# A change to a kernel

A Trainium2 kernel in raw Bass. Each change is traced through the code before it is run; then its result is given, and at the end why.

## The inputs

From the reference program:

~~~python
D_MODEL = 1024
BATCH = 1
SEQ = 512
DEPTH = 2
N_MIXERS = 2
N_LAYERS_A = (DEPTH + N_MIXERS - 1) // N_MIXERS
N_LAYERS_B = DEPTH // N_MIXERS
D_FF = 2816
FFN_RESIDUAL_SCALE = 0.5
N_SUBLAYER_NORMS = 6
SGU_DIM = 2 * D_MODEL
SGU_GROUPS = 8
SGU_GROUP_DIM = SGU_DIM // SGU_GROUPS
CHUNK = 128
CONV_DIM = D_MODEL
CONV_WIDTH = 31
EPS = 1e-6
kernel_name = "hybrid_sgu_conformer_conv_macaron"
_drawn_inputs = setup_inputs
def setup_inputs(seed: int = 0) -> dict:
    key = jax.random.key(seed)
    ks = jax.random.split(key, 18)
    f32 = jnp.float32
    nrm = lambda k, shape, scale: (jax.random.normal(k, shape, f32) * scale).astype(f32)
    x = jax.random.normal(ks[0], (BATCH, SEQ, D_MODEL), f32)
    norm_g = 1.0 + nrm(ks[1], (DEPTH, N_SUBLAYER_NORMS, D_MODEL), 0.05)
    ff_w_gate = nrm(ks[2], (DEPTH, 2, D_MODEL, D_FF), D_MODEL ** -0.5)
    ff_w_up = nrm(ks[3], (DEPTH, 2, D_MODEL, D_FF), D_MODEL ** -0.5)
    ff_w_down = nrm(ks[4], (DEPTH, 2, D_FF, D_MODEL), D_FF ** -0.5)
    sgu_w_in = nrm(ks[5], (N_LAYERS_A, D_MODEL, 2 * SGU_DIM), D_MODEL ** -0.5)
    sgu_ln_g = 1.0 + nrm(ks[6], (N_LAYERS_A, SGU_DIM), 0.05)
    sgu_ln_b = nrm(ks[7], (N_LAYERS_A, SGU_DIM), 0.02)
    sgu_w_spatial = nrm(ks[8], (N_LAYERS_A, SGU_GROUPS, CHUNK, CHUNK), CHUNK ** -0.5)
    sgu_b_spatial = 1.0 + nrm(ks[9], (N_LAYERS_A, SGU_GROUPS, CHUNK), 0.1)
    sgu_w_out = nrm(ks[10], (N_LAYERS_A, SGU_DIM, D_MODEL), SGU_DIM ** -0.5)
    conv_w_pw1 = nrm(ks[11], (N_LAYERS_B, D_MODEL, 2 * CONV_DIM), D_MODEL ** -0.5)
    conv_w_dw = nrm(ks[12], (N_LAYERS_B, CONV_WIDTH, CONV_DIM), CONV_WIDTH ** -0.5)
    conv_b_dw = nrm(ks[13], (N_LAYERS_B, CONV_DIM), 0.02)
    conv_ln_g = 1.0 + nrm(ks[14], (N_LAYERS_B, CONV_DIM), 0.05)
    conv_ln_b = nrm(ks[15], (N_LAYERS_B, CONV_DIM), 0.02)
    conv_w_pw2 = nrm(ks[16], (N_LAYERS_B, CONV_DIM, D_MODEL), CONV_DIM ** -0.5)
    return {
        "x": x, "norm_g": norm_g,
        "ff_w_gate": ff_w_gate, "ff_w_up": ff_w_up, "ff_w_down": ff_w_down,
        "sgu_w_in": sgu_w_in, "sgu_ln_g": sgu_ln_g, "sgu_ln_b": sgu_ln_b,
        "sgu_w_spatial": sgu_w_spatial, "sgu_b_spatial": sgu_b_spatial, "sgu_w_out": sgu_w_out,
        "conv_w_pw1": conv_w_pw1, "conv_w_dw": conv_w_dw, "conv_b_dw": conv_b_dw,
        "conv_ln_g": conv_ln_g, "conv_ln_b": conv_ln_b, "conv_w_pw2": conv_w_pw2,
    }
def setup_inputs(seed=0):
    import zlib
    import numpy as np
    out = dict(_drawn_inputs(seed))
    spreads = {}
    factors = {'sgu_ln_b': 6.467, 'conv_ln_b': 5.229}
    for name, (base, spread) in spreads.items():
        noise = np.random.default_rng([zlib.crc32(name.encode()), seed]).standard_normal(out[name].shape)
        drawn = base * np.exp(spread * noise) if base else spread * noise
        out[name] = __import__('jax').numpy.asarray(drawn.astype(out[name].dtype))
    for name, factor in factors.items():
        out[name] = (out[name] * factor).astype(out[name].dtype)
    return out
~~~

## The kernel

This version passes the check below. Parts that the changes do not touch are left out, as marked.

~~~python
from contextlib import ExitStack
import numpy as np
import concourse.bass as bass
from concourse import mybir
F32 = mybir.dt.float32
F32R = mybir.dt.float32r
ACT = mybir.ActivationFunctionType
ALU = mybir.AluOpType
P = 128
D_MODEL = 1024
T = 512
KT = D_MODEL // P
# ... lines 13 to 18 left out
GT = ST // GROUPS
GD = GT * P
CHUNK = 128
NC = T // CHUNK
TAPS = 31
PAD = TAPS - 1
X_TILES = 2
# ... lines 26 to 35 stand in the diff
DOWN = FH * P
PIECES = 4
PIECE = BLOCK // PIECES
O_NORM = 0
O_SGU_G = O_NORM + N_NORMS * KT
O_SGU_B = O_SGU_G + ST
# ... lines 42 to 45 left out
N_PARAM = O_DW + KT * TAPS
SUBLAYERS = [("ffn", 0, 1, 0), ("sgu", 2, 3, 0), ("ffn", 4, 5, 1),
# ... lines 48 to 53 left out
def plan(n_sub):
    phases, s0, in0, act0, prod0 = [], 0, 0, 0, 0
    for q, (kind, *_rest) in enumerate(SUBLAYERS[:n_sub]):
# ... lines 57 to 74 left out
def build_trunk(nc, x_in, params, sgu_spatial, sgu_bias, ffn_in_w, ffn_out_w, sgu_in_w, sgu_out_w,
                conv_in_w, conv_out_w, out, n_sub=len(SUBLAYERS)):
    phases = plan(n_sub)
    n_steps = phases[-1].s0 + phases[-1].steps
    with ExitStack() as ctx:
        base = -(-nc.sbuf_base // 64) * 64
        cursor = [base]
        def region(nbytes):
            at = cursor[0]
# ... lines 84 to 88 left out
        def sem(name):
            return ctx.enter_context(nc.semaphore(name))
# ... lines 91 to 110 left out
        conv_y = sb("conv_y", [P, KT, T], at=mid + 8192)
        conv_hi = sb("conv_hi", [P, KT, T], F32R, at=mid + 24576)
        pad_hi = sb("pad_hi", [P, 2, PAD + T], F32R, at=mid + 24576)
        pad_lo = sb("pad_lo", [P, 2, PAD + T], F32R, at=mid + 32768)
        conv_lo = sb("conv_lo", [P, KT, T], F32R, at=mid + 40960)
# ... lines 116 to 119 left out
        sq_sum = sb("sq_sum", [P, T], at=mid + 86016)
# ... lines 121 to 124 left out
        first = sb("first", [P, 2, T])
        second = sb("second", [P, 2, T])
        sq = sb("sq", [P, 2, T])
        acc = sb("acc", [P, T])
# ... lines 129 to 132 left out
        neg_c = diag[:].rearrange("p c n -> p (c n)")
        ident = sb("ident", [P, P])
        ones = sb("ones", [P, P])
# ... lines 136 to 149 left out
        bank = [ctx.enter_context(nc.psum_tensor(f"bank{i}", [P, T], F32)) for i in range(8)]
        IN_BANKS = [(0, 1), (2, 3)]
        FIRST_BANKS = [(4, 5), (2, 3)]
        OUT_BANKS = (4, 5)
        STAT, CAST = 6, 7
        MIX_BANKS = (6, 7)
        EVEN, ODD = 6, 7
        TAP_BANKS = (4, 5)
        LN_SUM, LN_CAST = 0, 1
        LN_PART, LN_STAT = 2, 3
        CONV_OUT_BANKS = (4, 5, 6, 7, 0, 1, 2, 3)
# ... lines 161 to 182 left out
        step_used = sem("step_used")
        proj_ready = sem("proj_ready")
        scaled = sem("scaled")
        act_done = sem("act_done")
# ... lines 187 to 189 left out
        half_step = sem("half_step")
# ... lines 191 to 193 left out
        stat_part_ready = sem("stat_part_ready")
        stat_ready = sem("stat_ready")
# ... lines 196 to 222 left out
        conv_in_ready = sem("conv_in_ready")
# ... lines 224 to 229 left out
        conv_part = sem("conv_part")
# ... lines 231 to 235 left out
        neg_c_ready = sem("neg_c_ready")
        shifted = sem("shifted")
        conv_sq = sem("conv_sq")
        conv_sq_free = sem("conv_sq_free")
        ln_part = sem("ln_part")
        ln_part_read = sem("ln_part_read")
        ln_stat = sem("ln_stat")
# ... lines 243 to 254 left out
        def _(sp):
            for ph in phases:
# ... lines 257 to 267 left out
                if ph.kind == "v":
# ... lines 269 to 271 left out
                    sp.wait_ge(step_used, ph.s0)
# ... lines 273 to 284 left out
        def _(pool):
            pool.memset(eps[:], EPS).then_inc(const_ready, 1)
            pool.memset(ones[:], 1.0).then_inc(const_ready, 1)
# ... lines 288 to 291 left out
            if n_sub > 1:
# ... lines 293 to 296 left out
                for g in range(GROUPS):
                    for c in range(NC):
                        pool.tensor_scalar(v_tok[:, g, c, :], v_tok[:, g, c, :], v_inv[:, c, :], v_off[:, c, :],
                                           ALU.mult, ALU.add).then_inc(v_normed, 1)
            if n_sub > CONV_SUB:
                adds = len(POOL_TAPS) - 1
                def statistics(t):
                    pool.wait_ge(conv_sq, t + 1)
                    if t == 1:
                        pool.tensor_tensor(acc[:], conv_y[:, 0, :], conv_y[:, 1, :], ALU.add).then_inc(conv_sq_free, 1)
                        pool.tensor_tensor(sq_sum[:], sq[:, 0, :], sq[:, 1, :], ALU.add).then_inc(conv_sq_free, 1)
                    elif t > 1:
                        pool.wait_ge(conv_sq_free, 2 * t + 2)
                        pool.tensor_tensor(acc[:], acc[:], conv_y[:, t, :], ALU.add).then_inc(conv_sq_free, 1)
                        pool.tensor_tensor(sq_sum[:], sq_sum[:], sq[:, t % 2, :], ALU.add).then_inc(conv_sq_free, 1)
# ... lines 312 to 331 stand in the diff
            for i in range(KT // X_TILES):
                tiles = slice(i * X_TILES, (i + 1) * X_TILES)
                act.dma_start(x_fm[:, tiles, :], x_in[:, tiles, :]).then_inc(x_loaded[i], 16)
            def settle():
                act.wait_ge(param_loaded, 16)
            def split_hi(s_static, i, stride, p, cols):
# ... lines 338 to 340 left out
                if s_static >= 2 or not isinstance(i, int):
                    act.wait_ge(step_used, s_static - 1 + stride * i)
                act.activation(w_hi[:, p, 0:cols], w_raw[:, p, 0:cols], ACT.Copy).then_inc(hi_done, 1)
            def hi_of_piece(s, j):
                at = slice(j * PIECE, (j + 1) * PIECE)
                act.activation(w_hi[:, s % 2, at], w_raw[:, s % 2, at],
                               ACT.Copy).then_inc(hi_piece if j < PIECES - 1 else hi_done, 1)
            def root_of(n):
                act.wait_ge(ms_ready, n + 1)
                act.activation(root[:], stat[:, 0:NC], ACT.Sqrt).then_inc(root_ready, 1)
            def diagonal(i, p, n, part):
                dst, w, j = (tap_hi, tap_lo)[part], (dwh, dwl)[part], PE_TAPS[n]
                act.activation(dst[:, p, n, :], ident[:], ACT.Identity,
                               scale=w[:, i, p, j:j + 1]).then_inc(diag_built, 1)
            def prepare_x(q, s0):
# ... lines 356 to 364 left out
                for k in range(KT):
# ... lines 366 to 376 left out
                    act.activation(sq[:, k % 2, :], x_fm[:, k, :], ACT.Square).then_inc(sq_ready, 1)
# ... lines 378 to 391 left out
                act.wait_ge(step_used, s0 + 2)
# ... lines 393 to 395 left out
                act.activation(rms_inv[:], bank[CAST][:], ACT.Copy).then_inc(rms_ready, 1)
            def evacuate(d_sq, e_static, e_dyn, n, dst, src):
                act.wait_ge(acc_done, 8 * n + e_static + e_dyn)
                act.activation(sq[:, d_sq, :], src, ACT.Square).then_inc(sq_ready, 1)
# ... lines 400 to 405 left out
            for ph in phases:
# ... lines 407 to 439 left out
                elif kind == "v":
# ... lines 441 to 450 left out
                    def body(i, peeled):
                        for p in range(2):
                            for j, buf in enumerate((first, second)):
                                act.wait_ge(scaled, 2 * ph.in0 + 2 * p + j + 1 + 4 * i)
                                act.activation(buf[:, p, :], buf[:, p, :], ACT.Gelu_apprx_tanh).then_inc(act_done, 1)
# ... lines 456 to 472 left out
                elif kind == "u":
                    vt = v_tok[:].rearrange("p (i t) c d -> p i t c d", t=2)
                    gt = gated[:].rearrange("p (i g) h t n -> p i g h t n", g=2)
                    def body(i):
                        for p in range(2):
                            if p or not isinstance(i, int):
                                act.wait_ge(mix_ready, p + 2 * i)
                            act.wait_ge(v_normed, NC * (p + 1) + 2 * NC * i)
                            settle()
                            act.activation(vs_hi[:], vt[:, i, p], ACT.Copy).then_inc(vs_hi_ready, 1)
                            for j, buf in enumerate((first, second)):
                                act.wait_ge(scaled, 2 * ph.in0 + 2 * p + j + 1 + 4 * i)
                                act.activation(buf[:, p, :], buf[:, p, :], ACT.Gelu_apprx_tanh).then_inc(act_done, 1)
                            split_hi(s0 + 2 + p, i, 2, p, ph.cols)
                            for j, buf in enumerate((first, second)):
                                act.wait_ge(prod_ready, ph.prod0 + 2 * p + j + 1 + 4 * i)
                                settle()
# ... lines 490 to 493 left out
                elif kind == "sgu_out":
                    n = post_norm(q)
                    def body(i, last):
                        for d in range(2):
                            act.wait_ge(step_used, s0 + d + 1 + 2 * i)
                            evacuate(d, d, 2 * i, n, y_p[:, i, d, :], bank[OUT_BANKS[d]][:])
# ... lines 500 to 504 left out
                elif kind == "conv_in":
                    adds = len(POOL_TAPS) - 1
                    assert 2 * adds % PRODUCTS == 0
                    def products(i, p, ns, last=False):
                        later = not isinstance(i, int) or i > 0
                        for n in ns:
                            if 0 < n <= len(PE_TAPS) and not last:
                                for part in range(2):
                                    diagonal(i + p, 1 - p, n - 1, part)
                            j = POOL_TAPS[n]
                            if n == 0:
                                if later:
                                    act.wait_ge(conv_part, 3 * (p - 1) + 6 * i)
                                    settle()
# ... lines 519 to 522 left out
                            m = p * adds + n - 1
                            if later or m >= PRODUCTS:
                                act.wait_ge(pool_sum, m - PRODUCTS + 1 + 2 * adds * i)
                                settle()
                            act.activation(tap_product[:, m % PRODUCTS, :], conv_pad[:, p, j:j + T],
                                           ACT.Identity, scale=dw[:, i, p, j:j + 1]).then_inc(product_ready, 1)
# ... lines 529 to 536 stand in the diff
                                settle()
                            act.activation(pad_hi[:, p, :], conv_pad[:, p, :], ACT.Copy).then_inc(pad_hi_ready, 1)
                            products(i, p, range(SPLIT_AFTER), last and p)
# ... lines 540 to 551 stand in the diff
                    act.activation(neg_c[:], bank[TAP_BANKS[0]][:], ACT.Copy, scale=-1.0 / P).then_inc(neg_c_ready, 1)
                    with pairs(act, 1, n_pairs - 1) as i:
                        body(i)
# ... lines 555 to 561 stand in the diff
                    act.activation(root[:], stat[:, 0:NC], ACT.Sqrt, scale=1.0 / D_MODEL, bias=eps[:, 0:1]).then_inc(ln_root, 1)
                    act.preload_act_table(ACT.Silu)
                    for k in range(KT):
                        act.wait_ge(conv_scaled, k + 1)
                        act.activation(conv_y[:, k, :], conv_y[:, k, :], ACT.Silu, scale=cln_g[:, k:k + 1],
                                       bias=cln_b[:, k:k + 1]).then_inc(prod_ready, 1)
                        act.wait_ge(prod_ready, ph.prod0 + k + 1)
                        act.activation(conv_hi[:, k, :], conv_y[:, k, :], ACT.Copy).then_inc(prod_hi, 1)
                elif kind == "conv_out":
                    n = post_norm(q)
                    def body(i, cols):
                        for p in range(2):
                            for d in range(2):
                                if d == 0:
                                    act.wait_ge(half_step, p + 1 + 2 * i)
                                else:
                                    act.wait_ge(step_used, s0 + p + 1 + 2 * i)
                                evacuate(d, 2 * p + d, 4 * i, n,
                                         y_out[:].rearrange("p (i t) n -> p i t n", t=4)[:, i, 2 * p + d, :],
                                         bank[CONV_OUT_BANKS[4 * i + 2 * p + d]][:])
# ... lines 582 to 588 left out
        def _(dve):
# ... lines 590 to 595 left out
            def lo_of_piece(q, s0, m, j):
# ... lines 597 to 601 left out
                at, slot = slice(j * PIECE, (j + 1) * PIECE), m % 2
                dve.tensor_tensor(w_lo[:, slot, at], w_raw[:, slot, at], w_hi[:, slot, at].bitcast(F32),
                                  ALU.subtract).then_inc(lo_piece if j < PIECES - 1 else split_done, 1)
            def clear_acc(n):
                dve.memset(acc[:], 0.0).then_inc(acc_done, 1)
            def add_sq(n, e_static, e_dyn, slot):
                dve.wait_ge(sq_ready, 8 * n + e_static + 1 + e_dyn)
                dve.wait_ge(acc_done, 8 * n + e_static + 1 + e_dyn)
                dve.tensor_tensor(acc[:], acc[:], sq[:, slot, :], ALU.add).then_inc(acc_done, 1)
            def columns(b, lo, hi):
                return bank[b][:, lo:hi].rearrange("p (c o) -> p c o", o=1)
            def inverse_root(n):
                dve.wait_ge(stat_part_ready, n + 1)
                dve.tensor_scalar(stat_part[:, 0:NC], columns(CAST, 0, NC), 1.0 / D_MODEL, EPS,
                                  ALU.mult, ALU.add).then_inc(part_ready, 1)
                dve.wait_ge(part_ready, n + 1)
                dve.wait_ge(stat_ready, n + 1)
                dve.scalar_tensor_tensor(out=stat[:, 0:NC], in0=columns(STAT, 0, NC), scalar=1.0 / D_MODEL,
                                         in1=stat_part[:, 0:NC], op0=ALU.mult, op1=ALU.add).then_inc(ms_ready, 1)
# ... lines 621 to 624 left out
            def diagonal(signal):
                dve.tensor_tensor(diag[:], ident[:].rearrange("p (o n) -> p o n", o=1).broadcast_to([P, NC, P]),
                                  inv[:].broadcast_to([P, NC, P]), ALU.mult).then_inc(signal, 1)
# ... lines 628 to 684 left out
            for ph in phases:
# ... lines 686 to 721 left out
                elif kind == "v":
# ... lines 723 to 726 left out
                    def stats(src, dst, t_static, i):
                        dve.wait_ge(v_copied, 2 * t_static + 2 + 4 * i)
                        for c in range(NC):
                            ins = dve.bn_stats(out=dst[:, c, :], in_=src[:, c, :])
# ... lines 731 to 748 left out
                    for c in range(NC):
                        ins = dve.bn_aggr(out=v_mv[:, c, :], in_=v_stats[:, c, :, :].rearrange("p g s -> p (g s)"))
                    ins.then_inc(v_ln, 1)
                    dve.wait_ge(v_ln, 1)
                    dve.tensor_scalar(v_var[:], v_mv[:, :, 1:2], EPS, None, ALU.add).then_inc(v_ln, 1)
# ... lines 754 to 758 left out
                elif kind == "u":
# ... lines 760 to 765 left out
                    def body(i):
                        for p in range(2):
# ... lines 768 to 770 left out
                            for j in range(GT):
                                dve.scalar_tensor_tensor(out=shift[:, j, :], in0=rs[:, i, p, :],
                                                         scalar=sgu_b[:, i, p, j:j + 1], in1=bs[:, i, p, :],
                                                         op0=ALU.mult, op1=ALU.add).then_inc(shift_ready, 1)
# ... lines 775 to 779 left out
                            for j in range(GT):
                                dve.scalar_tensor_tensor(
# ... lines 782 to 785 left out
                                    op0=ALU.mult, op1=ALU.add).then_inc(mixed_ready, 1)
                            for j, buf in enumerate((first, second)):
                                dve.wait_ge(act_done, ph.act0 + 2 * p + j + 1 + 4 * i)
# ... lines 789 to 791 left out
                            for j, buf in enumerate((first, second)):
# ... lines 793 to 809 left out
                elif kind == "conv_in":
                    cy = conv_y[:].rearrange("p (i t) n -> p i t n", t=2)
                    dve.memset(conv_pad[:, :, 0:PAD], 0.0).then_inc(pad_zeroed, 1)
                    dve.wait_ge(pad_zeroed, 1)
                    n_dve, n_products = len(DVE_TAPS), len(POOL_TAPS)
                    def put_together(y, p, t, i):
                        dve.wait_ge(tap_done, n_dve * (t + 1) + 2 * n_dve * i)
                        dve.wait_ge(pool_sum, (n_products - 1) * (t + 1) + 2 * (n_products - 1) * i)
                        dve.tensor_tensor(y, bank[EVEN][:], pool_acc[:, p, :], ALU.add).then_inc(conv_part, 1)
                        dve.wait_ge(conv_part, 3 * t + 1 + 6 * i)
                        dve.tensor_tensor(y, bank[ODD][:], y, ALU.add).then_inc(conv_part, 1)
                        dve.wait_ge(conv_part, 3 * t + 2 + 6 * i)
                        dve.wait_ge(pe_taps, t + 1 + 2 * i)
                        dve.tensor_tensor(y, bank[TAP_BANKS[p]][:], y, ALU.add).then_inc(conv_part, 1)
                    def body(i, banks):
                        later = not isinstance(i, int)
                        for p in range(2):
# ... lines 827 to 832 stand in the diff
                            dve.tensor_tensor(conv_pad[:, p, PAD:], first[:, p, :], second[:, p, :],
                                              ALU.mult).then_inc(conv_in_ready, 1)
                            if p:
                                put_together(cy[:, i, 0, :], 0, 0, i)
                            elif later:
                                put_together(cy[:, i - 1, 1, :], 1, -1, i)
# ... lines 839 to 842 left out
                            for n, j in enumerate(DVE_TAPS):
                                if later and n == SPLIT_AFTER:
                                    split_lo(s0 + 2 + p, i, 2, p, ph.cols)
                                dst, src, w = bank[(EVEN, ODD)[n % 2]][:], conv_pad[:, p, j:j + T], dw[:, i, p, j:j + 1]
                                if n >= 2:
                                    dve.wait_ge(tap_done, n_dve * p + n - 1 + 2 * n_dve * i)
                                if n >= 2 or (n == 0 and later):
                                    if n == 0:
                                        dve.wait_ge(neg_c_ready, 1)
                                    ins = dve.scalar_tensor_tensor(out=dst, in0=src, scalar=w, in1=dst if n else neg_c[:],
                                                                   op0=ALU.mult, op1=ALU.add)
                                else:
                                    ins = dve.tensor_scalar(dst, src, w, None, ALU.mult)
                                ins.then_inc(tap_done, 1)
# ... lines 857 to 859 left out
                    put_together(cy[:, n_pairs - 1, 1, :], 1, ph.steps - 1, 0)
                    dve.wait_ge(ln_part, 1)
                    dve.tensor_scalar(stat_part[:], columns(LN_PART, 0, 2 * NC), 1.0, None, ALU.mult).then_inc(ln_part_read, 1)
                    def centre(k):
                        dve.scalar_tensor_tensor(out=conv_y[:, k, :], in0=bank[LN_SUM][:], scalar=-1.0 / D_MODEL,
                                                 in1=conv_y[:, k, :], op0=ALU.mult, op1=ALU.add).then_inc(centred, 1)
                    dve.wait_ge(ln_part_read, 1)
                    dve.wait_ge(ln_stat, 1)
                    dve.tensor_tensor(stat[:], columns(LN_STAT, 0, 2 * NC), stat_part[:], ALU.add).then_inc(ln_step, 1)
                    dve.wait_ge(ln_step, 1)
                    dve.scalar_tensor_tensor(out=stat_part[:, 0:NC], in0=stat[:, 0:NC], scalar=-1.0 / D_MODEL,
                                             in1=stat[:, 0:NC], op0=ALU.mult, op1=ALU.mult).then_inc(ln_step, 1)
                    dve.wait_ge(ln_step, 2)
                    dve.tensor_tensor(stat[:, 0:NC], stat[:, NC:2 * NC], stat_part[:, 0:NC], ALU.add).then_inc(ln_step, 1)
# ... lines 874 to 881 left out
                    for k in range(KT + 2):
                        if k < KT:
                            dve.wait_ge(centred, k + 1)
                            dve.tensor_tensor(conv_y[:, k, :], conv_y[:, k, :], bank[LN_CAST][:],
# ... lines 886 to 888 left out
                        if k >= 2:
                            dve.wait_ge(prod_hi, ph.prod0 + k - 1)
                            dve.tensor_tensor(conv_lo[:, k - 2, :], conv_y[:, k - 2, :],
                                              conv_hi[:, k - 2, :].bitcast(F32), ALU.subtract).then_inc(prod_lo, 1)
# ... lines 893 to 903 left out
                    residual_and_prepare(q, q + 1 if q + 1 < n_sub else None, s0 + ph.steps)
        @block.tensor
        def _(pe):
            def product(dst, slot, col, x_h, x_l, start, stop):
                w_h, w_l = w_hi[:, slot, col:col + P], w_lo[:, slot, col:col + P]
# ... lines 909 to 926 stand in the diff
            def broadcast_norm(n):
                pe.wait_ge(diag_ready, n + 1)
                broadcast(CAST, cast_ready)
            def first_steps(ph):
                q, n, s0 = ph.sub, pre_norm(ph.sub), ph.s0
                pe.wait_ge(split_done, s0 + 1)
                spots = [(t, j, bank[FIRST_BANKS[t][j]][:]) for t in range(2) for j in range(2)]
                for k in range(KT):
# ... lines 935 to 947 left out
                    for t, j, dst in spots:
                        col = (2 * k + j) * P
                        ins = pe.matmul(dst, w_hi[:, t, col:col + P], xn_lo[:, k, :], start=False, stop=(k == KT - 1))
                        if k == KT - 1:
                            ins.then_inc(step_used if j else proj_ready, 1)
                    if k % 2 and k < KT - 1:
                        ins.then_inc(cols_used, 1)
            def third_step_first_tile(ph):
                for k in range(KT):
# ... lines 957 to 960 left out
                    ins = product(bank[IN_BANKS[0][0]][:], 0, 2 * k * P, xn_hi[:, k, :], xn_lo[:, k, :],
# ... lines 962 to 964 left out
                ins.then_inc(proj_ready, 1)
            def in_tile(p, j):
                for k in range(KT):
                    ins = product(bank[IN_BANKS[p][j]][:], p, (2 * k + j) * P, xn_hi[:, k, :], xn_lo[:, k, :],
                                  k == 0, k == KT - 1)
                ins.then_inc(step_used if j else proj_ready, 1)
            def in_step(p):
                in_tile(p, 0)
                in_tile(p, 1)
            pe.wait_ge(const_ready, 4)
            for ph in phases:
# ... lines 976 to 978 left out
                def begin(i, p, second_pair):
                    if second_pair and p == 0:
# ... lines 981 to 983 left out
                    pe.wait_ge(scaled, 2 * ph.in0 + 2 * p - 2 + 4 * i)
                    in_tile(p, 0)
                def in_pair(i, second_pair):
                    for p in range(2):
                        begin(i, p, second_pair)
                        in_tile(p, 1)
# ... lines 990 to 993 left out
                if kind == "conv_in":
                    def taps(i, p, t_static):
                        pe.wait_ge(diag_built, 2 * len(PE_TAPS) * (t_static + 1) + 4 * len(PE_TAPS) * i)
                        pe.wait_ge(pad_ready, t_static + 1 + 2 * i)
                        if t_static >= 2 or not isinstance(i, int):
                            pe.wait_ge(conv_part, 3 * (t_static - 1) + 6 * i)
                        for n, j in enumerate(PE_TAPS):
                            dst, x_h, x_l = bank[TAP_BANKS[p]][:], pad_hi[:, p, j:j + T], pad_lo[:, p, j:j + T]
                            pe.matmul(dst, tap_hi[:, p, n, :], x_h, start=(n == 0), stop=False)
                            pe.matmul(dst, tap_hi[:, p, n, :], x_l, start=False, stop=False)
                            ins = pe.matmul(dst, tap_lo[:, p, n, :], x_h, start=False, stop=(n == len(PE_TAPS) - 1))
                        ins.then_inc(pe_taps, 1)
                    def conv_pair(i, second_pair):
                        for p in range(2):
                            begin(i, p, second_pair)
# ... lines 1009 to 1036 stand in the diff
                if kind == "ffn_out":
                    def body(i, last):
                        for d in range(2):
                            pe.wait_ge(out_bank_free, ph.out0 + d + 1 + 2 * i)
                            for half in range(2):
                                pe.wait_ge(split_done, s0 + 2 * d + half + 1 + 4 * i)
                                pe.wait_ge(prod_lo, ph.prod0 + FH * (half + 1))
                                for kk in range(FH):
                                    k = half * FH + kk
                                    ins = product(bank[OUT_BANKS[d]][:], half, kk * P, h_hi[:, k, :], h_lo[:, k, :],
                                                  k == 0, k == FT - 1)
                                ins.then_inc(step_used, 1)
# ... lines 1049 to 1053 left out
                if kind == "v":
                    def turn(i, p, t_static):
                        for j, buf in enumerate((first, second)):
                            pe.wait_ge(act_done, ph.act0 + 2 * t_static + j + 1 + 4 * i)
                            if not isinstance(i, int) or i or t_static:
                                pe.wait_ge(v_copied, 2 * t_static + j - 1 + 4 * i)
                            for c in range(NC):
                                ins = pe.transpose(bank[MIX_BANKS[j]][:, c * P:(c + 1) * P],
                                                   buf[:, p, c * P:(c + 1) * P], ident[:])
                            ins.then_inc(v_turned, 1)
                    def v_pair(i, second_pair):
                        for p in range(2):
                            begin(i, p, second_pair)
                            in_tile(p, 1)
                            if p:
                                turn(i, 0, 0)
                            elif second_pair:
# ... lines 1071 to 1078 left out
                    for j in range(2):
                        ins = pe.matmul(bank[OUT_BANKS[j]][:], ones[:],
                                        ws_raw[:, 4 * j:4 * j + 4, :].rearrange("p g t -> p (g t)"), start=True, stop=True)
                    ins.then_inc(rowsum_mm, 1)
                    turn(0, 1, 2 * n_pairs - 1)
                if kind == "u":
                    wsh = ws_hi[:].rearrange("p (i g) t -> p i g t", g=2)
                    wsl = ws_lo[:].rearrange("p (i g) t -> p i g t", g=2)
                    with pairs(pe, 0, n_pairs) as i:
                        for p in range(2):
                            pe.wait_ge(split_done, s0 + p + 1 + 2 * i)
                            pe.wait_ge(scaled, 2 * ph.in0 + 2 * p - 2 + 4 * i)
# ... lines 1091 to 1096 left out
                            for j in range(GT):
                                for c in range(NC):
                                    dst = bank[MIX_BANKS[j]][:, c * CHUNK:(c + 1) * CHUNK]
# ... lines 1100 to 1102 left out
                                    ins = pe.matmul(dst, v_l, wsh[:, i, p, :], start=False, stop=True)
                            ins.then_inc(mix_ready, 1)
                if kind == "sgu_out":
                    def body(i, last):
                        for d in range(2):
                            pe.wait_ge(out_bank_free, ph.out0 + d + 1 + 2 * i)
                            pe.wait_ge(split_done, s0 + d + 1 + 2 * i)
                            for k in range(ST):
                                if k in (0, ST - 4, ST - 2):
                                    pe.wait_ge(prod_lo, ph.prod0 + (ST - 4 if k == 0 else k + 2))
                                ins = product(bank[OUT_BANKS[d]][:], d, k * P, gated[:, k // GT, 0, k % GT, :],
                                              gated[:, k // GT, 1, k % GT, :], k == 0, k == ST - 1)
                                if last and d == 1 and k == ST // 2:
                                    sum_of_acc(post_norm(q))
                            ins.then_inc(step_used, 1)
                    with pairs(pe, 0, n_pairs - 1) as i:
# ... lines 1119 to 1140 stand in the diff
def kernel(x, norm_g, ff_w_gate, ff_w_up, ff_w_down, sgu_w_in, sgu_ln_g, sgu_ln_b, sgu_w_spatial, sgu_b_spatial,
           sgu_w_out, conv_w_pw1, conv_w_dw, conv_b_dw, conv_ln_g, conv_ln_b, conv_w_pw2, _n_sub=len(SUBLAYERS)):
    import concourse.bacc as bacc
    from concourse.bass_utils import run_bass_kernel_spmd
    f = lambda a: np.asarray(a)
    feature = lambda a, tiles: f(a).reshape(tiles, P).T
    def in_blocks(parts, pairs_of_tiles):
        tiled = [f(w).reshape(KT, P, -1, P) for w in parts]
        return np.stack([np.stack([tiled[w][:, :, t, :] for w, t in step], axis=1).transpose(2, 0, 1, 3).reshape(P, BLOCK)
                         for step in pairs_of_tiles])
    gate, up = f(ff_w_gate).reshape(4, D_MODEL, D_FF), f(ff_w_up).reshape(4, D_MODEL, D_FF)
    down = f(ff_w_down).reshape(4, 2, FH, P, KT, P)
    arrays = {
        "x_in": f(x).reshape(T, KT, P).transpose(2, 1, 0),
        "params": np.concatenate(
            [f(norm_g).reshape(N_NORMS, KT, P).transpose(2, 0, 1).reshape(P, N_NORMS * KT),
             feature(sgu_ln_g, ST), feature(sgu_ln_b, ST), feature(conv_b_dw, KT), feature(conv_ln_g, KT),
             feature(conv_ln_b, KT),
             f(conv_w_dw).reshape(TAPS, KT, P).transpose(2, 1, 0).reshape(P, KT * TAPS)], axis=1),
        "sgu_spatial": f(sgu_w_spatial).reshape(GROUPS, CHUNK, CHUNK).transpose(2, 0, 1),
        "sgu_bias": f(sgu_b_spatial).reshape(GROUPS, CHUNK),
        "ffn_in_w": np.stack([in_blocks((gate[q], up[q]), [((0, t), (1, t)) for t in range(FT)]) for q in range(4)]),
        "ffn_out_w": down.transpose(0, 4, 1, 3, 2, 5).reshape(4, 2 * KT, P, DOWN),
# ... lines 1164 to 1170 stand in the diff
    arrays = {name: np.ascontiguousarray(a) for name, a in arrays.items()}
    args = {name: nc.dram_tensor(name, a.shape, mybir.dt.from_np(a.dtype), kind="ExternalInput").ap()
            for name, a in arrays.items()}
    out = nc.dram_tensor("out", (P, KT, T), F32, kind="ExternalOutput").ap()
    build_trunk(nc, out=out, n_sub=_n_sub, **args)
    r = run_bass_kernel_spmd(nc, [arrays], core_ids=[0])
    return np.ascontiguousarray(np.asarray(r.results[0]["out"]).transpose(2, 1, 0)).reshape(1, T, D_MODEL)
~~~

## The check

Each version is built for the chip and then run in the instruction-level simulator with its race detector on. The run must end, and the outputs must be finite and agree with the reference within bounds. A version can fail by a data race, a semaphore race, a deadlock, NaN or inf, wrong values, a read of memory that it has not written, or a refusal by the build. The simulator fills memory that was never written with NaN and refuses most reads of bytes that still belong to an earlier tile.

## Change 1, to the kernel above

~~~diff
--- before.py
+++ after.py
@@ -26,10 +26,10 @@
 BROADCAST_AT = 1
 IN_FUNCTION = {"ffn": ACT.Silu, "sgu": ACT.Gelu_apprx_tanh, "conv": ACT.Sigmoid}
 PE_TAPS = range(0, 8)
-POOL_TAPS = range(8, 19)
-DVE_TAPS = range(19, TAPS)
-PRODUCTS = 4
-SPLIT_AFTER = 4
+POOL_TAPS = range(8, 18)
+DVE_TAPS = range(18, TAPS)
+PRODUCTS = 3
+SPLIT_AFTER = 2
 EPS = 1e-6
 N_NORMS = 12
 BLOCK = 2 * KT * P
@@ -312,20 +312,19 @@
                 pool.wait_ge(product_ready, 1)
                 pool.memset(sq_sum[:], 0.0).then_inc(conv_sq_free, 4)
                 for t in range(KT):
+                    if t == 2:
+                        pool.wait_ge(neg_c_ready, 1)
+                        for k in range(2):
+                            pool.wait_ge(conv_part, 3 * (k + 1))
+                            pool.tensor_tensor(conv_y[:, k, :], conv_y[:, k, :], neg_c[:], ALU.add).then_inc(shifted, 1)
+                    if t >= 3:
+                        statistics(t - 2)
                     for n in range(adds):
                         pool.wait_ge(product_ready, t * (adds + 1) + n + 2)
                         if t or n:
                             pool.wait_ge(pool_sum, t * adds + n)
                         pool.tensor_tensor(pool_acc[:, t % 2, :], pool_acc[:, t % 2, :],
                                            tap_product[:, (t * adds + n) % PRODUCTS, :], ALU.add).then_inc(pool_sum, 1)
-                    if t == 2:
-                        pool.wait_ge(neg_c_ready, 1)
-                        pool.wait_ge(conv_part, 6)
-                        for k in range(2):
-                            pool.tensor_tensor(conv_y[:, k, :], conv_y[:, k, :], neg_c[:], ALU.add).then_inc(shifted, 1)
-                    if t >= 3:
-                        statistics(t - 2)
-                statistics(KT - 2)
         @block.scalar
         def _(act):
             act.dma_start(par[:], params).then_inc(param_loaded, 16)
@@ -529,8 +528,14 @@
                     def body(i, last=False):
                         later = not isinstance(i, int) or last
                         for p in range(2):
-                            act.wait_ge(scaled, 2 * ph.in0 + 2 * p + 2 + 4 * i)
-                            act.activation(second[:, p, :], second[:, p, :], ACT.Sigmoid).then_inc(act_done, 1)
+                            if later:
+                                act.wait_ge(shifted, p + 1)
+                                act.wait_ge(conv_part, 3 * (p - 1) + 6 * i)
+                                act.wait_ge(conv_sq_free, 4 * i + 2 * p - 2)
+                                settle()
+                                act.activation(sq[:, p, :], cy[:, i - 1, p, :], ACT.Square).then_inc(conv_sq, 1)
+                            act.wait_ge(scaled, 2 * ph.in0 + 2 * p + 1 + 4 * i)
+                            act.activation(first[:, p, :], first[:, p, :], ACT.Sigmoid).then_inc(act_done, 1)
                             act.wait_ge(conv_in_ready, p + 1 + 2 * i)
                             if later or p:
                                 act.wait_ge(pe_taps, p + 2 * i)
@@ -540,12 +545,6 @@
                             if later:
                                 split_hi(s0 + 2 + p, i, 2, p, ph.cols)
                             products(i, p, range(SPLIT_AFTER, len(POOL_TAPS)), last and p)
-                            if later:
-                                act.wait_ge(shifted, p + 1)
-                                act.wait_ge(conv_part, 3 * (p - 1) + 6 * i)
-                                act.wait_ge(conv_sq_free, 4 * i + 2 * p - 2)
-                                settle()
-                                act.activation(sq[:, p, :], cy[:, i - 1, p, :], ACT.Square).then_inc(conv_sq, 1)
                     cy = conv_y[:].rearrange("p (i t) n -> p i t n", t=2)
                     body(0)
                     act.wait_ge(c_ready, 1)
@@ -555,7 +554,7 @@
                     body(n_pairs - 1, True)
                     for k in (KT - 2, KT - 1):
                         act.wait_ge(conv_part, 3 * (k + 1))
-                        act.wait_ge(conv_sq_free, 2 * k + 2)
+                        act.wait_ge(conv_sq_free, 2 * k + (2 if k < KT - 1 else 0))
                         act.activation(sq[:, k % 2, :], conv_y[:, k, :], ACT.Square).then_inc(conv_sq, 1)
                     act.preload_act_table(ACT.Sqrt)
                     act.wait_ge(ln_step, 3)
@@ -827,6 +826,7 @@
                             scale_banks(ph, i, p, banks, 0)
                             scale_banks(ph, i, p, banks, 1)
                             dve.wait_ge(act_done, ph.act0 + p + 1 + 2 * i)
+                            dve.wait_ge(scaled, 2 * ph.in0 + 2 * p + 2 + 4 * i)
                             if later:
                                 dve.wait_ge(pe_taps, p - 1 + 2 * i)
                                 dve.wait_ge(product_ready, n_products * (p - 1) + 2 * n_products * i)
@@ -909,18 +909,19 @@
                 pe.matmul(dst, w_h, x_h, start=start, stop=False)
                 pe.matmul(dst, w_h, x_l, start=False, stop=False)
                 return pe.matmul(dst, w_l, x_h, start=False, stop=stop)
-            def column_sums(b, at, part, signal):
+            def column_sums(b, at, parts, signal):
                 for c in range(NC):
-                    ins = pe.matmul(bank[b][:, at + c:at + c + 1], part[:, c * P:(c + 1) * P], ones[:, 0:1],
-                                    start=True, stop=True)
+                    for j, part in enumerate(parts):
+                        ins = pe.matmul(bank[b][:, at + c:at + c + 1], part[:, c * P:(c + 1) * P], ones[:, 0:1],
+                                        start=(j == 0), stop=(j == len(parts) - 1))
                 if signal:
                     ins.then_inc(signal, 1)
             def sum_of_acc(n):
                 pe.wait_ge(acc_done, 8 * n + 8)
-                column_sums(CAST, 0, acc, stat_part_ready)
+                column_sums(CAST, 0, (acc[:],), stat_part_ready)
             def sum_of_last(n):
                 pe.wait_ge(sq_ready, 8 * n + 8)
-                column_sums(STAT, 0, sq[:, 1, :], stat_ready)
+                column_sums(STAT, 0, (sq[:, 1, :],), stat_ready)
             def broadcast(b, signal):
                 pe.matmul(bank[b][:], ones[:], diag[:].rearrange("p c n -> p (c n)"), start=True,
                           stop=True).then_inc(signal, 1)
@@ -1009,28 +1010,30 @@
                             if second_pair and p == 0:
                                 taps(0, 0, 0)
                             elif second_pair:
-                                taps(0, 0, 2)
-                            else:
-                                taps(i, 1 - p, p - 1)
-                            in_tile(p, 1)
-                            if second_pair and p == 0:
                                 pe.wait_ge(conv_part, 3)
                                 pe.matmul(bank[TAP_BANKS[0]][:], ones[:], conv_y[:, 0, :], start=True,
                                           stop=True).then_inc(c_ready, 1)
                                 taps(0, 1, 1)
+                            else:
+                                taps(i, 1 - p, p - 1)
+                            in_tile(p, 1)
+                            if second_pair and p:
+                                taps(0, 0, 2)
                     conv_pair(1, True)
                     with pairs(pe, 2, n_pairs) as i:
                         conv_pair(i, False)
                     taps(0, 1, KT - 1)
                     pe.wait_ge(scaled, 2 * ph.in0 + 2 * KT)
-                    pe.wait_ge(conv_sq_free, 2 * KT)
-                    column_sums(LN_PART, 0, acc, None)
-                    column_sums(LN_PART, NC, sq_sum, ln_part)
+                    pe.wait_ge(conv_sq_free, 2 * KT - 2)
+                    pe.wait_ge(conv_sq, KT - 1)
+                    column_sums(LN_PART, 0, (acc[:], conv_y[:, KT - 2, :]), None)
+                    column_sums(LN_PART, NC, (sq_sum[:], sq[:, 0, :]), ln_part)
                     pe.matmul(bank[LN_SUM][:], ones[:], acc[:], start=True, stop=False)
+                    pe.matmul(bank[LN_SUM][:], ones[:], conv_y[:, KT - 2, :], start=False, stop=False)
                     pe.wait_ge(conv_part, 3 * KT)
-                    column_sums(LN_STAT, 0, conv_y[:, KT - 1, :], None)
+                    column_sums(LN_STAT, 0, (conv_y[:, KT - 1, :],), None)
                     pe.wait_ge(conv_sq, KT)
-                    column_sums(LN_STAT, NC, sq[:, 1, :], ln_stat)
+                    column_sums(LN_STAT, NC, (sq[:, 1, :],), ln_stat)
                     pe.matmul(bank[LN_SUM][:], ones[:], conv_y[:, KT - 1, :], start=False, stop=True).then_inc(ln_sum, 1)
                     pe.wait_ge(ln_diag, 1)
                     broadcast(LN_CAST, ln_cast)
@@ -1119,22 +1122,22 @@
                         body(i, False)
                     body(n_pairs - 1, True)
                 if kind == "conv_out":
+                    def out_product(d, k):
+                        ins = product(bank[CONV_OUT_BANKS[d]][:], d // 2 % 2, (d % 2 * KT + k) * P, conv_hi[:, k, :],
+                                      conv_lo[:, k, :], k == 0, k == KT - 1)
+                        if k == KT - 1:
+                            ins.then_inc(step_used if d % 2 else half_step, 1)
                     pe.wait_ge(split_done, s0 + 2)
                     for k in range(KT):
                         pe.wait_ge(prod_lo, ph.prod0 + k + 1)
-                        for d in range(4):
-                            ins = product(bank[CONV_OUT_BANKS[d]][:], d // 2, (d % 2 * KT + k) * P, conv_hi[:, k, :],
-                                          conv_lo[:, k, :], k == 0, k == KT - 1)
-                            if k == KT - 1:
-                                ins.then_inc(step_used if d % 2 else half_step, 1)
-                    for d in range(4, KT):
+                        for d in range(3):
+                            out_product(d, k)
+                    for d in range(3, KT):
                         pe.wait_ge(split_done, s0 + d // 2 + 1)
                         for k in range(KT):
-                            ins = product(bank[CONV_OUT_BANKS[d]][:], d // 2 % 2, (d % 2 * KT + k) * P, conv_hi[:, k, :],
-                                          conv_lo[:, k, :], k == 0, k == KT - 1)
+                            out_product(d, k)
                             if d == KT - 1 and k == KT // 2:
                                 sum_of_acc(post_norm(q))
-                        ins.then_inc(step_used if d % 2 else half_step, 1)
                 if kind in ("ffn_out", "sgu_out", "conv_out"):
                     sum_of_last(post_norm(q))
                     broadcast_norm(post_norm(q))
@@ -1164,7 +1167,7 @@
         "sgu_in_w": in_blocks((f(sgu_w_in)[0],), [((0, ST + 2 * g), (0, ST + 2 * g + 1)) for g in range(GROUPS)]
                               + [((0, 2 * g), (0, 2 * g + 1)) for g in range(GROUPS)]),
         "sgu_out_w": f(sgu_w_out)[0].reshape(ST, P, KT, P).transpose(2, 1, 0, 3).reshape(KT, P, ST * P),
-        "conv_in_w": in_blocks((f(conv_w_pw1)[0],), [((0, t), (0, KT + t)) for t in range(KT)]),
+        "conv_in_w": in_blocks((f(conv_w_pw1)[0],), [((0, KT + t), (0, t)) for t in range(KT)]),
         "conv_out_w": f(conv_w_pw2)[0].reshape(KT, P, KT // 2, 2, P).transpose(2, 1, 3, 0, 4).reshape(KT // 2, P, BLOCK),
     }
     nc = bacc.Bacc("TRN2", target_bir_lowering=False, num_devices=1)
~~~

### Trace

1. Hunks in order.
- Constants: pool taps 11→10, DVE taps 12→13, `PRODUCTS` 4→3, `SPLIT_AFTER` 4→2.
- Pool: the shift and `statistics(t - 2)` move ahead of tile t's sums; `statistics(KT - 2)` goes; the shift waits `conv_part` per tile.
- ACT `body`: Square moves to the front, and the sigmoid moves from `second` to `first` on an earlier `scaled` count.
- ACT tail: the k=7 wait on `conv_sq_free` falls from 16 to 14.
- DVE: a `scaled` wait before the gate product.
- PE `column_sums`: a tuple of parts, with start and stop per part.
- PE `conv_pair`: the C matmul and `taps(0, 1, 1)` go into p=1; `taps(0, 0, 2)` goes after `in_tile(1, 1)`.
- PE LN: tile 6 is added on PE, banks 0 and 2.
- `conv_out`: three outputs interleaved by k, five serial.
- Host: the two halves of `conv_in_w` swap.

2. Constants. The tap ranges 0–7, 8–17, 18–30 cover 31 taps once. `adds`=9, so `2 * adds % PRODUCTS` is 18%3=0 and the assert holds. ACT slot `m % 3` with m=9p+n-1 and Pool slot `(t * 9 + n) % 3` agree, as 18i is a multiple of 3. Overwrite guard: m=3 of tile 0 waits `pool_sum` 1, the sum that read slot 0. Tile 2, m=0 waits 0-3+1+18=16, covering product 15, also slot 0. Diagonals need n=1..8, and n runs to 9, so all eight are built. The allocation of `tap_product` is left out; the index only shrinks.

3. DVE taps. With 13, n alternates banks 6 and 7 from n=0; n≥2 waits `tap_done` 13p+n-1+26i, which covers tap n-2, the same bank's previous write. `put_together` waits 13(t+1). At tile starts, its own `conv_part` waits finish the reads of banks 6 and 7 before the third add is issued. `split_lo` at n=2 needs ACT's split after products 0 and 1. Product 1 of tile 2 waits `pool_sum` 16 and the split waits `step_used` s0+3, both from work already issued. No cycle there.

4. Does moving the shift before tile 2's sums deadlock? Pool at t=2 waits `neg_c_ready`, then `conv_part` 3, and raises `shifted` to 1; then it waits `conv_part` 6. Tile 1 is put together by DVE in step 2, after `act_done` of step 2. ACT step 2 begins with Square: `shifted` 1, `conv_part` 3·(-1)+6=3, `conv_sq_free` 2 (the memset gave 4). All are available, so the sigmoid runs. DVE then needs `product_ready` 10, `tap_done` 26, `pool_sum` 18 and `pe_taps` 2, none from Pool's tile 2. `conv_part` reaches 6, Pool shifts tile 1, and its sums resume. ACT meanwhile can block at m=3 on `pool_sum` 19, which follows once Pool passes the shift.

5. `pe_taps` 2 under the new PE order. PE: `begin(1,0)`, `taps(0,0,0)`, `in_tile(0,1)`, then `begin(1,1)` on `scaled` 4 (steps 0 and 1), `in_tile(1,0)`, `conv_part` 3, C, `taps(0,1,1)`. `scaled` 4 precedes DVE's tile 0 put-together, and that needs only `pe_taps` 1. Step 3's weights are not split in the ACT body's `later` branch, whose first split is step 4; that earlier split is in left-out lines. C writes bank 4 after `conv_part` 3, when DVE's read of bank 4 is done. `taps(0,1,1)` waits `diag_built` 32 (tile 1 built in ACT step 0) and `pad_ready` 2. ACT waits `c_ready` only after `body(0)`, whose waits reach `pe_taps` 1. It closes.

6. `taps(0,0,2)` after `in_tile(1,1)`: does step 3 need it earlier? DVE step 3's product waits `pe_taps` 2; ACT's `pad_hi` in step 3 waits `pe_taps` 3, after the sigmoid. PE's `in_tile(1,1)` asks for nothing from these. The bank 4 rewrite against ACT's `neg_c` copy rests on `pad_ready` 3, following the step-2 pad; the `pad_lo` lines are left out, and this wait is unchanged. The loop then does tile 3 at i=2, so `pe_taps` counts 0,1,2,3 in order.

7. Statistics counts. Pool t=3 does `statistics(1)`, on `conv_sq` 2: the squares of tiles 0 and 1, issued at ACT steps 2 and 3. Result 6. t=4: `statistics(2)` waits `conv_sq` 3 and `conv_sq_free` 6. ACT's step 4 Square waits 4·2-2=6, met at t=3. At t=7: ACT waits `conv_part` 18 (DVE step 6) and `conv_sq_free` 12 (`statistics(4)`, Pool t=6); then `statistics(5)` reaches 4+10=14. From step 3 on, each Square waits on step t-1 at most, so the sigmoid behind it is not caught in a loop.

8. Tail. k=6 writes `sq` slot 0 after 14; its last reader is `statistics(4)`, at 12. k=7 writes slot 1 after 14; its last reader is `statistics(5)`, included in 14. PE waits 14, equal to `2 * KT - 2`, and `conv_sq` 7. The seventh Square is tile 6, ordered after `conv_part` 21, so `conv_y` tile 6 and `sq` slot 0 are both complete. Nothing rewrites slot 0 while PE reads it; k=7 takes slot 1.

9. Is two-part accumulation in one bank safe? The Trainium skill's PSUM page says a `first_mm` clears the whole bank's bits over its quadrants, and a matmul without it accumulates where the bit is set. The parts are the inner loop: column c gets start, then add, before column c+1 clears bits. Finished columns keep their data, so this holds. LN_SUM in bank 0 has start on `acc`, add tile 6, add tile 7; the intervening groups use bank 3. The sums therefore contain tiles 0–5, 6 and 7 once each. Operands are fp32 SBUF into PSUM, columns ≤512.

10. Gate swap. Host step t now holds (KT+t, t), so j=0 is the gate. ACT waits `scaled` 2p+1+4i, which is j=0, as the `u` phase's `2 * p + j + 1` shows, and applies Sigmoid to `first`. DVE multiplies `first` and `second`; `second` is now DVE's own write, and this same-engine read-after-write needs a wait or an explicit drain. The new wait at 2p+2+4i supplies it. `act_done` counts are unchanged. The value is sigmoid(gate)·value as before.

11. `conv_out`. d=0..2 use slots 0,0,1; d=3 uses slot 1 with `split_done` s0+2. `step_used` goes to d=1 then d=3, when slots 0 and 1 are respectively finished: d=0 precedes d=1 at k=7, d=2 precedes d=3. `half_step`: d=0,2,4,6. ACT reads in order d with matching counts. Banks 0–3 are taken from d=4, after `prod_lo` of all eight tiles, beyond the LN reads. `sum_of_acc` at d=7 writes bank 7 (d=3's output) after `acc_done` 8n+8, seven tiles squared. ACT's further read in `evacuate` is left out. The last matmul still carries the increment.

12. Weighing: no cycle, uncovered overwrite or missing term was found. The riskiest new access is PE's read of `conv_y[:, KT - 2, :]` and `sq[:, 0, :]`, closed by `pe.wait_ge(conv_sq, KT - 1)`. What remains is in left-out lines, such as `scale_banks` and the early weight splits. The forecast is a pass.

Verdict before the run: it passes the check (chance of passing: 87 in 100).

### Result

The version passed the check.

## Why change 1 passed

A near version failed with a data race:

~~~text
RaceCondition: Single-core race (core 0)
READ(second_81) without proper synchronization with prior op WRITE(second_81) which is DVE instruction #812, but this READ is only synchronized with DVE instructions through #811.
Prior Instruction I-4306 : DVE TensorTensor wait:S[step_used]>=139 out=[dt.float32@second_81_set:[[1024, 128], [1, 512]]] in=[dt.float32@bank5_set:[[512, 128], [1, 512]], dt.float32@rms_inv_85_set:[[512, 128], [1, 512]]] op=AluOpType.mult  update:S[scaled]++1
[cut]
~~~

From that version to this one (the hunks that bear on the fault; 10 others are left out):

~~~diff
--- before.py
+++ after.py
@@ -828,4 +827,5 @@
                             scale_banks(ph, i, p, banks, 1)
                             dve.wait_ge(act_done, ph.act0 + p + 1 + 2 * i)
+                            dve.wait_ge(scaled, 2 * ph.in0 + 2 * p + 2 + 4 * i)
                             if later:
                                 dve.wait_ge(pe_taps, p - 1 + 2 * i)
~~~

The easiest place to break it is the gate swap. `Sigmoid` now works on `first`, so `act_done` proves only that `first` was scaled. DVE's product into `conv_pad` still reads `second`, which DVE itself wrote in the scaling just before. The line `dve.wait_ge(scaled, 2 * ph.in0 + 2 * p + 2 + 4 * i)` covers that write: two increments per step, the second for `second`.

The near version lacks this DVE wait; its message fits the `first` sigmoid and the `2 * p + 1` wait being already there, though those lines are not printed. Its message names WRITE(`second_81`) as DVE instruction #812, I-4306, a TensorTensor from `bank5` that increments `scaled`. The READ is synchronized only through #811, likely the scaling into `first`, which ACT waited for. The reader is cut; likely it is the `conv_pad` product.

In the passing kernel before the change, ACT waited `2 * p + 2` and worked on `second`, so `act_done` ordered both scalings before DVE's product.

The rule comes from the message, and the VectorE page agrees: the DRAIN does not make a same-engine read-after-write safe, and a semaphore does. Nothing was run on a chip.

The reordered Pool, ACT and PE work holds by counts: `statistics(1)` to `statistics(5)` raise `conv_sq_free` from 4 to 14, and tile 6 reaches PE after `conv_sq` 7.

The trace in hindsight. Step 10 decided it: it saw that `second` is now DVE's own write, read back by DVE, and named the wait that closes it, the very line missing from the near version. The final step ranked another access as riskiest, the PE read of tile 6.

False: step 5, "that needs only `pe_taps` 1". The tile 0 `put_together` also waits `tap_done` 13, `pool_sum` 9 and its own `conv_part` 1 and 2. The conclusion stands.

Steps 2, 3, 5, 6 and 11 rested partly on left-out lines (the size of `tap_product`, early splits, `pad_lo`, the rest of `evacuate`). The pass settles those doubts for the simulator only.

To carry over. When an activation moves from one of two buffers to the other, check which write its completion count still proves; a buffer the same VectorE wrote and now reads directly needs a wait that covers that write, or an explicit drain.
